# A change to a kernel

A Trainium2 kernel in raw Bass. Each change is traced through the code before it is run; then its result is given, and at the end why.

## The inputs

From the reference program:

~~~python
D_MODEL = 1024
BATCH = 1
SEQ = 512
DEPTH = 2
CTX_LEN = 256
GRID_W = 64
N_EVEN = (DEPTH + 1) // 2
N_ODD = DEPTH // 2
EPS = 1e-6
N_MOD = 6
D_FF = 4 * D_MODEL
C_HYENA = D_MODEL // 2
HYENA_ORDER = 2
HYENA_SHORT_W = 3
N_BANDS = 16
FILTER_EMB = 1 + 2 * N_BANDS
FILTER_HIDDEN = 64
DECAY_MIN = math.log(100.0) / 1.5
DECAY_MAX = math.log(100.0) / 0.3
DIFF_HEAD_DIM = 64
DIFF_V_DIM = 2 * DIFF_HEAD_DIM
DIFF_HEADS = (D_MODEL // 2) // DIFF_V_DIM
C_DIFF = DIFF_HEADS * DIFF_V_DIM
QK_WIDTH = DIFF_HEADS * 2 * DIFF_HEAD_DIM
HY_WIDTH = 3 * C_HYENA
D_EVEN_IN = HY_WIDTH + 2 * QK_WIDTH + C_DIFF
EVEN_SPLITS = (HY_WIDTH, HY_WIDTH + QK_WIDTH, HY_WIDTH + 2 * QK_WIDTH)
KV_START = HY_WIDTH + QK_WIDTH
ROPE_AXIS = DIFF_HEAD_DIM // 2
ROPE_BASE = 10000.0
Q_BLOCK = 128
D_RNN = 1280
RG_BLOCKS = 16
RG_BS = D_RNN // RG_BLOCKS
RG_CONV_W = 4
RG_CONV_LEFT = 2
RG_C = 8.0
kernel_name = 'hybrid_hyena_diffattn_rglru_dit'
~~~

The reference program's inputs, by name, type and shape:

~~~text
x: float32 [1, 512, 1024]
c: float32 [1, 1024]
ctx: float32 [1, 256, 1024]
c_ctx: float32 [1024]
ada_w: float32 [2, 1024, 6144]
ada_b: float32 [2, 6144]
norm1_g: float32 [2, 1024]
norm2_g: float32 [2, 1024]
mlp_w1: float32 [2, 1024, 4096]
mlp_w2: float32 [2, 4096, 1024]
final_g: float32 [1024]
ev_w_in: float32 [1, 1024, 3072]
ev_w_out: float32 [1, 1024, 1024]
hy_short_w: float32 [1, 3, 1536]
hy_short_b: float32 [1, 1536]
hy_f_w1: float32 [1, 33, 64]
hy_f_b1: float32 [1, 64]
hy_f_w2: float32 [1, 64, 64]
hy_f_b2: float32 [1, 64]
hy_f_w3: float32 [1, 64, 2048]
hy_f_b3: float32 [1, 2048]
hy_f_freq: float32 [1, 64]
hy_f_decay: float32 [1, 2, 2, 512]
hy_bias: float32 [1, 2, 512]
df_lq1: float32 [1, 64]
df_lk1: float32 [1, 64]
df_lq2: float32 [1, 64]
df_lk2: float32 [1, 64]
df_subln_g: float32 [1, 128]
od_w_in: float32 [1, 1024, 2560]
od_w_out: float32 [1, 1280, 1024]
rg_conv_w: float32 [1, 4, 1280]
rg_conv_b: float32 [1, 1280]
rg_wa: float32 [1, 2, 16, 80, 80]
rg_ba: float32 [1, 2, 1280]
rg_wx: float32 [1, 2, 16, 80, 80]
rg_bx: float32 [1, 2, 1280]
rg_lam: float32 [1, 2, 1280]
~~~

## The kernel

This version passes the check below. Parts that the changes do not touch are left out, as marked.

~~~python
import math
from contextlib import ExitStack
import numpy as np
import concourse.bass as bass
from concourse import mybir
F32 = mybir.dt.float32
F32R = mybir.dt.float32r
ALU = mybir.AluOpType
ACT = mybir.ActivationFunctionType
AX = mybir.AxisListType
P = 128
D = 1024
KT = D // P
LAT, CTX = 512, 256
TOK = LAT + CTX
TT = TOK // P
LT, CT = LAT // P, CTX // P
EPS = 1e-6
CH = 512
CHT = CH // P
HEADS = 4
HD = 64
DFF = 4096
DR = 1280
RT = DR // P
RB = 80
NCHUNK = 4
WCOLS = 256
RING = 4
LAM_INIT = 0.8 - 0.6 * math.exp(-0.3 * 0)
ADA_BLOCKS = 6 * D // WCOLS
# ... lines 32 to 42 left out
U_MLP0 = U_EVOUT + 8
U_ODIN = U_MLP0 + 64
# ... lines 45 to 50 stand in the diff
for _name, _n, _by in (("xt", KT, "a"), ("khat", 24, "a"), ("hyv", 4, "d"), ("v", 4, "a"), ("hyx", 8, "d"), ("qk", 8, "a"),
                       ("inv0", 4, "d"), ("inv1", 4, "d"), ("wout", KT, "d"),
                       ("mlp0", 0, "")):
    TILES[_name] = len(_order)
# ... lines 55 to 57 left out
    TILES[_name] = len(_order)
# ... lines 59 to 70 left out
FREED = []
# ... lines 72 to 81 left out
COL = {}
# ... lines 83 to 87 left out
CHUNK_T = 5
RECTS = []
PAIRS = []
for _b in range(8):
    _cuts = sorted({RB * _b, RB * (_b + 1)} | {128 * k for k in range(6) if RB * _b < 128 * k < RB * (_b + 1)})
    _parts = list(zip(_cuts[:-1], _cuts[1:]))
    for _r in _parts:
        for _c in _parts:
            RECTS.append((_b, _r[0], _r[1], _c[0], _c[1]))
            _pair = (_c[0] // 128, _r[0] // 128)
            if _pair not in PAIRS:
# ... lines 99 to 104 stand in the diff
    for n in (LAT, CTX):
# ... lines 106 to 130 left out
def backbone(nc, A, out):
    C = {n: A[n] for n in A if n.startswith("k_")}
    with ExitStack() as ctx:
        def sb(name, shape, at=ctx, dt=F32):
            return at.enter_context(nc.sbuf_tensor(name, shape, dt))
        def sem(name):
            return ctx.enter_context(nc.semaphore(name))
        XT = sb("XT", [P, KT, TOK])
        ring = sb("ring", [P, RING, KT * WCOLS])
        ident = sb("ident", [P, P])
        ones = sb("ones", [P, P])
# ... lines 142 to 145 left out
        rs = sb("rs", [P, TOK])
        tmpA = sb("tmpA", [P, 2, TOK])
# ... lines 148 to 153 stand in the diff
        with ExitStack() as s:
# ... lines 155 to 166 left out
            decay = sb("decay", [P, 2048], s)
# ... lines 168 to 174 stand in the diff
            with ExitStack() as s2:
# ... lines 176 to 179 left out
        with ExitStack() as s:
            vt = sb("vt", [P, TT, CH], s)
            qk = sb("qk", [P, 8, TOK], s)
# ... lines 183 to 190 left out
            with ExitStack() as s2:
                osb = sb("osb", [P, HEADS, TOK], s2)
                E = sb("E", [P, 4, TOK], s2)
                Am = sb("Am", [P, 2, TOK], s2)
                aT = sb("aT", [P, TT, TOK], s2)
                mx = sb("mx", [P, 48], s2)
# ... lines 197 to 199 left out
        with ExitStack() as s:
            sb("keep_vt", [P, TT, CH], s)
            con_lat = sb("con_lat", [P, 2, LT, LAT], s)
            con_ctx = sb("con_ctx", [P, 2, CT, CTX], s)
            KR = 2
            kring = sb("kring", [P, KR, 2, CH], s)
            pt = sb("pt", [P, 4, CH], s)
# ... lines 207 to 212 stand in the diff
            sb("keep_osb2", [P, HEADS, TOK], s)
            ws_o = sb("ws_o", [P, 2, 2, KT * P], s, F32R)
        with ExitStack() as s:
# ... lines 216 to 218 left out
            araw = sb("araw", [P, KT * WCOLS], s)
            aacc1 = sb("aacc1", [P, 2, WCOLS], s)
        with ExitStack() as s:
            gel = sb("gel", [P, RT, LAT], s)
            xc = sb("xc", [P, RT, TOK], s)
# ... lines 224 to 227 left out
                WG = sb("WG", [P, 2, 2, NP_, P], s2)
                Rg = sb("Rg", [P, CHUNK_T, TOK], s2)
                Ig = sb("Ig", [P, CHUNK_T, TOK], s2)
                Tg = sb("Tg", [P, CHUNK_T, TOK], s2)
                a2 = tmpA
                hs = sb("hs", [P, CHUNK_T, LAT], s2)
                hctx = sb("hctx", [P, CTX], s2)
# ... lines 235 to 247 left out
        ring2 = ring
        def unit_ws(u):
            for first, w in ((U_MLP1, ws_m), (U_ODOUT, ws_g), (U_ODIN, ws_d), (U_MLP0, ws_m), (U_EVOUT, ws_o),
                             (U_EVIN, ws_e)):
# ... lines 252 to 257 stand in the diff
        wl_ready = sem("wl_ready")
        ada_used = [sem("ada_used_dve"), sem("ada_used_pe")]
        ada_in = sem("ada_in")
        ada_sum = sem("ada_sum")
        arow_full = sem("arow_full")
        arow_ready = sem("arow_ready")
        arow_turned = sem("arow_turned")
# ... lines 265 to 270 left out
        ld_x12 = sem("ld_x12")
# ... lines 272 to 276 left out
        acc_full = sem("acc_full")
        acc_free = {"a": sem("acc_free_act"), "d": sem("acc_free_dve")}
# ... lines 279 to 289 left out
        ada_full = sem("ada_full")
# ... lines 291 to 316 left out
        s_full = sem("s_full")
        nmx_ready = sem("nmx_ready")
        exp_done = sem("exp_done")
        a_ready = sem("a_ready")
        at_full = sem("at_full")
        at_ready = sem("at_ready")
        o_full = sem("o_full")
        o_copied = sem("o_copied")
        osq_ready = sem("osq_ready")
        oss_full = sem("oss_full")
        oms_ready = sem("oms_ready")
        orms_ready = sem("orms_ready")
        on_ready = sem("on_ready")
        o_ready = sem("o_ready")
# ... lines 331 to 334 left out
        h_ready = sem("h_ready")
# ... lines 336 to 341 stand in the diff
        sig_ready = sem("sig_ready")
        tg_ready = sem("tg_ready")
        a_gate = sem("a_gate")
        bsq_ready = sem("bsq_ready")
        b_root = sem("b_root")
        hh_ready = sem("hh_ready")
        yo_ready = sem("yo_ready")
# ... lines 349 to 353 left out
        dve_chain = sem("dve_chain")
        ot_sent = [sem(f"ot_sent{i}") for i in range(2)]
        def col(name, m=0):
            i, at, _ = COL[name]
            return cols[:, i, at + m:at + m + 1]
        def colrange(name, a, n):
            i, at, _ = COL[name]
            return cols[:, i, at + a:at + a + n]
        def lat_ctx(both):
            return ((0, 0, LAT), (1, LAT, TOK)) if both else ((0, 0, LAT),)
        block = ctx.enter_context(nc.Block())
        @block.sync
        def _(sp):
# ... lines 367 to 408 left out
            sp.wait_ge(acc_full, TILES["hyv"])
            for i in range(KS):
                sp.wait_ge(kst_out[i], 16 * len(range(i, 24, KS)))
# ... lines 412 to 414 left out
            for j in range(12):
                load_block(B_EVIN + j, view(A["ev_w_in"][0], EVIN_COLS[j] * WCOLS))
                if j >= 6 and j % 2 == 0:
# ... lines 418 to 428 stand in the diff
                if n >= KR:
                    sp.wait_ge(y_ready, n - KR + 1)
                sp.dma_start(kring[:, n % KR, :, :], khat[n // TT, n % TT]).then_inc(k_in[n % KR], 16)
            for j in range(4):
                load_block(B_EVOUT + j, view(A["ev_w_out"][0], j * WCOLS))
# ... lines 434 to 472 stand in the diff
            for t in range(LT):
# ... lines 474 to 478 left out
        def _(pe):
            def claim(n, i=None, per=0):
                if n >= 2:
                    by, k = FREED[n - 2]
                    pe.wait_ge(acc_free[by], k if i is None else i * per + k)
# ... lines 484 to 528 left out
            def ada_pair(x):
                b = 2 * x + 1
                arrived(b)
                if x >= 1:
                    pe.wait_ge(arow_ready, x)
                for k in range(KT):
                    last = pe.matmul(M[0:2, 2, 0:WCOLS], silu_c[:, k, :], ring[:, b % RING, k * WCOLS:(k + 1) * WCOLS],
                                     start=(k == 0), stop=(k == KT - 1))
                last.then_inc(ada_used[1], 1)
            def ada_finish(x):
                pe.wait_ge(arow_ready, x + 1)
                for m in range(2):
                    at = 4 * (2 * x + 1) + 2 * m
                    last = pe.transpose(M[:, 3, at:at + 2], arow[0:2, m * P:(m + 1) * P], ident[0:2, 0:2])
                last.then_inc(arow_turned, 1)
                pe.wait_ge(ada_sum, x + 1)
                ada_columns(2 * x, aacc0).then_inc(ada_full, 1)
# ... lines 546 to 548 left out
            kn = TILES["khat"]
# ... lines 550 to 556 stand in the diff
                        c0 = (2 * o + f) * CH
# ... lines 558 to 564 stand in the diff
                        for part, src in ((0, hsum), (1, hdif)):
                            claim(kn)
                            for t in range(nt):
# ... lines 568 to 573 stand in the diff
                pe.wait_ge(sq_added, KT * norms[0])
                for _, a, z in lat_ctx(both):
                    last = pe.matmul(Mf[:, a:z], ones[:, :], rs[:, a:z], start=True, stop=True)
# ... lines 577 to 623 left out
            def flip(u):
                h, t = units[u]
                pe.wait_ge(a_ready, u + 1)
                if u >= 1:
                    pe.wait_ge(at_ready, u)
                for k in range(0 if t < LT else LT, TT):
                    last = pe.transpose(Mf[:, 1024 + k * P:1024 + (k + 1) * P], Am[:, u % 2, k * P:(k + 1) * P], ident[:, :])
                last.then_inc(at_full, 1)
            def values(h):
# ... lines 633 to 639 stand in the diff
                for k in range(LT, TT):
# ... lines 641 to 646 stand in the diff
                if u >= 1:
# ... lines 648 to 660 stand in the diff
                pe.wait_ge(vt_ready, TT * (2 * o + 1))
# ... lines 662 to 685 left out
            for j in range(KT):
# ... lines 687 to 689 left out
                project(n, U_EVOUT + j, mixr, ready=(mix_lo, lambda k: k + 1) if j == 0 else None
                        ).then_inc(acc_full, 1)
            def mlp(u0, n0, layer, both):
                h0 = 32 * layer
                ada = 0
                with pe.Fori(0, NCHUNK) as i:
                    for j in range(16):
                        split(u0 + j, i, 16)
# ... lines 698 to 704 stand in the diff
            def mlp_ready(n):
# ... lines 706 to 711 left out
            for j in range(2 * RT):
# ... lines 713 to 715 left out
                project(n, U_ODIN + j, xo, both=(j >= RT), ready=(hl_ready, lambda k: 2 * KT + k + 1) if j == 0 else None
                        ).then_inc(acc_full, 1)
# ... lines 718 to 724 stand in the diff
                        for g in range(2):
                            claim(n)
                            for x, p in enumerate(mine):
                                for _, a, z in lat_ctx(True):
# ... lines 729 to 731 left out
                            last.then_inc(acc_full, 1)
# ... lines 733 to 751 left out
        def _(act):
            chain = [0]
            def link(ins):
                chain[0] += 1
                ins.then_inc(act_chain, 1)
                act.wait_ge(act_chain, chain[0])
            def full(n, i=None, per=0):
                act.wait_ge(acc_full, n + 1 if i is None else i * per + n + 1)
# ... lines 760 to 773 left out
            def hi_unit(u, i=None, per=0):
# ... lines 775 to 779 left out
                if u >= 2:
                    old = UNIT_TILE[u - 2] + 1
                    act.wait_ge(acc_full, old if i is None else i * 16 + old)
                act.activation(w[:, u % 2, 0, 0:kt * P].rearrange("p (k n) -> p k n", k=kt), raw, ACT.Copy
                               ).then_inc(wh_ready, 1)
            kn = 0
            for o in range(2):
                for t in range(TT):
                    u = o * TT + t
                    act.wait_ge(sp_ready, 1)
                    if u >= 1:
# ... lines 791 to 800 stand in the diff
                    if kn >= KS:
                        act.wait_ge(kst_out[kn % KS], 16 * (kn // KS))
                    act.activation(kst[:, kn % KS, :], acc[:, n % 2, 0:CH], ACT.Copy,
# ... lines 804 to 809 stand in the diff
                shift = 24 * which
                for k in range(KT):
# ... lines 812 to 815 left out
                    act.activation(tmpA[:, k % 2, 0:w], XT[:, k, 0:w], ACT.Square).then_inc(sq_ready, 1)
                act.wait_ge(ms_ready, i + 1)
                act.activation(rs[:, 0:w], rs[:, 0:w], ACT.Sqrt).then_inc(rms_ready, 1)
# ... lines 819 to 867 left out
            def exps(u):
                for j in range(2):
# ... lines 870 to 872 left out
                    if g >= 4:
                        act.wait_ge(a_ready, (g - 4) // 2 + 1)
                    act.activation(E[:, g % 4, a:TOK], acc[:, j, a:TOK], ACT.Exp, bias=nmx[:, g:g + 1],
                                   scale=HD ** -0.5, accum_out=sm[:, g:g + 1]).then_inc(exp_done, 1)
            def take_turned(u):
# ... lines 878 to 880 left out
                if t == 0 and h >= 1:
# ... lines 882 to 887 stand in the diff
                if u >= 1:
                    take_turned(u - 1)
                    if (u - 1) % TT == TT - 1:
# ... lines 891 to 910 stand in the diff
                hi_unit(U_EVOUT + j)
            def mlp(n0, r0, both):
                w = TOK if both else LAT
                u0 = U_MLP0 if both else U_MLP1
                with act.Fori(0, NCHUNK) as i:
                    hi_unit(u0, i)
                    hi_unit(u0 + 1, i)
                    for j in range(8):
                        full(n0 + j, i, 16)
                        if j >= 2:
                            act.wait_ge(h2_ready, i * 8 + r0 + j - 1)
# ... lines 922 to 936 left out
            for j in range(2 * RT):
                n = TILES["g"] + j
                full(n)
                if j < RT:
                    act.activation(gel[:, j, :], acc[:, n % 2, 0:LAT], ACT.Gelu_apprx_tanh
                                   ).then_inc(acc_free["a"], 1)
                else:
                    act.activation(xc[:, j - RT, :], acc[:, n % 2, 0:TOK], ACT.Identity,
                                   scale=col("conv_w", RT + j), bias=col("conv_b", j - RT)).then_inc(u_mid, 1)
# ... lines 946 to 980 stand in the diff
                hi_unit(U_ODOUT + j)
            act.wait_ge(acc_free["d"], FREED[TILES["odout"] + KT - 1][1])
            normalise(3, xm, 1, 1, both=False)
            mlp(TILES["mlp1"], 32, False)
            act.wait_ge(acc_free["d"], FREED[TILES["out"] - 1][1])
# ... lines 986 to 995 left out
        def _(dve):
            chain = [0]
            def link(ins):
                chain[0] += 1
                ins.then_inc(dve_chain, 1)
                dve.wait_ge(dve_chain, chain[0])
            def full(n, i=None, per=0):
                dve.wait_ge(acc_full, n + 1 if i is None else i * per + n + 1)
# ... lines 1004 to 1028 left out
            dve.scalar_tensor_tensor(spl[:, 0, :], lam, -1.0, lam, ALU.mult, ALU.max).then_inc(sp_in, 1)
# ... lines 1030 to 1035 left out
            for m in range(19, 0, -2):
                link(dve.tensor_tensor(spl[:, 3, :], spl[:, 3, :], spl[:, 2, :], ALU.mult))
                link(dve.tensor_scalar(spl[:, 3, :], spl[:, 3, :], 1.0 / m, None, ALU.add))
# ... lines 1039 to 1047 stand in the diff
                link(dve.tensor_reduce(lams[:, i:i + 1], lamt[:, 2 * i, :], AX.X, ALU.add))
            dve.sem_inc(lam_arg, 1)
# ... lines 1050 to 1052 left out
            dve.tensor_scalar(lams[:, 3:4], col("subln"), 1.0 - LAM_INIT, None, ALU.mult).then_inc(sp_ready, 1)
            def modulation(l):
                src = M[:, 3, 0:96].rearrange("p (m c) -> p m c", c=2)
# ... lines 1056 to 1063 left out
            def ada_products(w, dst, step, then):
                for k in range(KT):
                    for c in range(2):
                        src = w[:, k * WCOLS:(k + 1) * WCOLS]
                        if k == 0:
                            last = dve.tensor_scalar(dst[:, c, :], src, silu_c[:, k, c:c + 1], None, ALU.mult)
                        else:
                            last = dve.scalar_tensor_tensor(dst[:, c, :], src, silu_c[:, k, c:c + 1], dst[:, c, :],
                                                            ALU.mult, ALU.add)
                    if k < KT - 1:
                        step(last, k)
                last.then_inc(then, 1)
            dve.wait_ge(silu_ready, 1)
# ... lines 1077 to 1089 stand in the diff
                    dve.wait_ge(h_env, u + 1)
                    if t == 0 and o == 1:
                        dve.wait_ge(acc_full, TILES["khat"] + 12)
                    dve.tensor_tensor(he[:, 0, :, :], M[:, 0:2, :], env[:, 0, :, :], ALU.mult).then_inc(h_used, 1)
                    dve.wait_ge(h_used, u + 1)
                    if t in (0, LT):
                        link(dve.memset(he[0:1, 0, 1, :], 0.0))
                        link(dve.tensor_tensor(he[0:1, 0, 0, :], he[0:1, 0, 0, :], hyb[0:1, o * CH:(o + 1) * CH],
                                               ALU.add))
# ... lines 1099 to 1104 stand in the diff
                for k in range(KT):
                    dve.wait_ge(sq_ready, i * KT + k + 1)
                    if k == 0:
                        dve.tensor_copy(rs[:, 0:w], tmpA[:, 0, 0:w]).then_inc(sq_added, 1)
                    else:
                        dve.wait_ge(sq_added, i * KT + k)
                        dve.tensor_tensor(rs[:, 0:w], rs[:, 0:w], tmpA[:, k % 2, 0:w], ALU.add).then_inc(sq_added, 1)
                dve.wait_ge(ss_full, i + 1)
                dve.tensor_scalar(rs[:, 0:w], Mf[:, 0:w], 1.0 / D, EPS, ALU.mult, ALU.add).then_inc(ms_ready, 1)
# ... lines 1114 to 1133 left out
            def taps(n, dst, mid, name, tiles, j, left, width):
# ... lines 1135 to 1137 left out
                for x, (tap, a, z) in enumerate(todo):
                    d = tap - left
                    lo, hi = (a - d, z) if d < 0 else (a, z - d)
                    ins = dve.scalar_tensor_tensor(dst[:, lo:hi], acc[:, n % 2, lo + d:hi + d],
# ... lines 1142 to 1144 left out
                    else:
                        ins.then_inc(acc_free["d"], 1)
# ... lines 1147 to 1150 left out
            for j in range(8):
                dve.wait_ge(swap_full, j + 1)
                if j >= 1:
                    dve.wait_ge(rope_done, j)
# ... lines 1155 to 1160 stand in the diff
                for j in range(2):
# ... lines 1162 to 1169 left out
                link(dve.tensor_scalar(E[:, g + 1, a:TOK], E[:, g + 1, a:TOK], rec[:, 2 * u + 1:2 * u + 2],
                                       lams[:, 2:3], ALU.mult, ALU.mult))
                if u >= 2:
# ... lines 1173 to 1187 stand in the diff
                    dve.wait_ge(fwd_full, g + 1)
                    dve.wait_ge(k_in[g % KR], 16 * (g // KR + 1))
                    if f == 0 and o == 1:
                        dve.wait_ge(acc_full, TILES["inv0"] + 4)
# ... lines 1192 to 1214 left out
            def mlp(n0, layer, both):
# ... lines 1216 to 1218 left out
                with dve.Fori(0, NCHUNK) as i:
                    dve.wait_ge(acc_free["d"], i * 8 + k)
                    ada = 0
                    for j in range(16):
# ... lines 1223 to 1237 left out
                        if layer == 0 and j in ADA_AFTER:
# ... lines 1239 to 1249 left out
                            dve.sem_inc(ada_used[0], 1)
# ... lines 1251 to 1257 left out
            dve.wait_ge(ada1_summed, ADA_BLOCKS)
            modulation(1)
            dve.wait_ge(mod_ready, 2)
# ... lines 1261 to 1297 stand in the diff
            mlp(TILES["mlp1"], 1, False)
            normalise(4, 1, 0, both=False, final=True)
        @block.gpsimd
        def _(pool):
            def lo_unit(u, i=None):
                _, raw = unit_raw(u)
# ... lines 1304 to 1309 left out
            def lo_stream(i, dst, both=True):
                w = TOK if both else LAT
                for k in range(KT):
                    pool.wait_ge(hi_ready, i * KT + k + 1)
# ... lines 1314 to 1324 stand in the diff
            for j in range(2, 24):
                lo_unit(U_EVIN + j)
            for k in range(KT):
                pool.wait_ge(mix_hi, k + 1)
                src = Z[:, k, :] if k < 4 else osb[:, k - 4, :]
                pool.tensor_tensor(mixr[:, 1, k, :], src, mixr[:, 0, k, :].bitcast(F32), ALU.subtract
                                   ).then_inc(mix_lo, 1)
# ... lines 1332 to 1340 stand in the diff
            for j in range(2, 2 * RT):
                lo_unit(U_ODIN + j)
            for k in range(RT):
# ... lines 1344 to 1366 left out
~~~

## The check

Each version is built for the chip and then run in the instruction-level simulator with its race detector on. The run must end, and the outputs must be finite and agree with the reference within bounds. A version can fail by a data race, a semaphore race, a deadlock, NaN or inf, wrong values, a read of memory that it has not written, or a refusal by the build. The simulator fills memory that was never written with NaN and refuses most reads of bytes that still belong to an earlier tile.

## Change 1, to the kernel above

~~~diff
--- before.py
+++ after.py
@@ -45,6 +45,7 @@
 U_ODOUT = U_ODIN + 20
 U_MLP1 = U_ODOUT + 8
 ADA_PER_CHUNK = ADA_BLOCKS // NCHUNK
+ADA_LOAD = (1, 4, 6, 8, 12, 14)
 ADA_AFTER = (1, 3, 5, 9, 11, 13)
 TILES = {}
 _order = []
@@ -99,6 +100,8 @@
                 PAIRS.append(_pair)
 PAIRS.sort()
 NP_ = len(PAIRS)
+GATE_TILES = [(ch, d, m) for ch in range(2) for d in range(2) for m in range(CHUNK_T)]
+GROUPS = [GATE_TILES[a:a + n] for q in range(4) for a, n in ((5 * q, 3), (5 * q + 3, 2))]
 def constants():
     out = {}
     feats = []
@@ -148,6 +151,7 @@
         tmpB = sb("tmpB", [P, 2, TOK])
         lams = sb("lams", [P, 4])
         spl = sb("spl", [P, 8, 20])
+        gbias = sb("gbias", [P, 2, 20])
         acc = ctx.enter_context(nc.psum_tensor("acc", [P, 2, 1024], F32))
         M = ctx.enter_context(nc.psum_tensor("M", [P, 4, 512], F32))
         Mf = M[:, :, :].rearrange("p a b -> p (a b)")
@@ -168,7 +172,8 @@
             hyb = sb("hyb", [1, 1024], s)
             env = sb("env", [P, 1, 2, CH], s)
             he = sb("he", [P, 1, 2, CH], s)
-            KS = 6
+            KS = 4
+            env0 = sb("env0", [P, NP_ * P], s)
             kst = sb("kst", [P, KS, CH], s)
             aacc0 = sb("aacc0", [P, 2, WCOLS], s)
             arow = sb("arow", [2, WCOLS], s)
@@ -207,6 +212,7 @@
             sb("keep_osb", [P, HEADS, TOK], s)
             Y = sb("Y", [P, 2, TT, CH], s)
             Z = sb("Z", [P, 4, TOK], s)
+            sb("keep_stats", [P, 4 * 48], s)
             x12 = sb("x12", [P, 8, TOK], s)
         with ExitStack() as s:
             mixr = sb("mixr", [P, 2, KT, TOK], s, F32R)
@@ -252,6 +258,7 @@
                 if u >= first:
                     return w
         khat = nc.dram_tensor("khat", (2, TT, P, 2, CH), F32, kind="Internal").ap()
+        wgd = nc.dram_tensor("wgd", (2, P, 2, 2, NP_, P), F32, kind="Internal").ap()
         x12d = nc.dram_tensor("x12d", (8, P, TOK), F32, kind="Internal").ap()
         w_in = [sem(f"w_in{i}") for i in range(RING)]
         wh_ready = sem("wh_ready")
@@ -336,6 +343,7 @@
         g_ready = sem("g_ready")
         ld_wg = sem("ld_wg")
         wg_zero = sem("wg_zero")
+        wg_built = sem("wg_built")
         sp_exp = sem("sp_exp")
         sp_ready = sem("sp_ready")
         sp_in = sem("sp_in")
@@ -418,11 +426,11 @@
                     for x in range(4 * (j // 2 - 3), 4 * (j // 2 - 3) + 4) if j <= 8 else ():
                         sp.wait_ge(acc_free["d"], FREED[TILES["hyx"] + x][1])
                         sp.dma_start(x12d[x], stg[:, x % 4, :]).then_inc(x_out[x % 4], 16)
-            sp.wait_ge(o_ready, HEADS)
-            sp.wait_ge(o_full, HEADS)
             for i in range(4):
                 sp.wait_ge(x_out[i], 32)
+            sp.wait_ge(acc_full, TILES["qk"] + 8)
             sp.dma_start(x12[:, :, :], x12d.rearrange("c p n -> p c n")).then_inc(ld_x12, 16)
+            sp.wait_ge(o_full, HEADS)
             sp.dma_start(con_lat[:, :, :, :], C["k_con_lat"].rearrange("s k p n -> p s k n")).then_inc(ld_con, 16)
             sp.dma_start(con_ctx[:, :, :, :], C["k_con_ctx"].rearrange("s k p n -> p s k n")).then_inc(ld_con, 16)
             for n in range(2 * TT):
@@ -434,39 +442,23 @@
             def mlp_stream(b0, layer):
                 if layer:
                     sp.wait_ge(wl_ready, U_MLP1)
-                adas = A["ada_w"][1].rearrange("(k p) (c n) -> c p k n", p=P, n=WCOLS)
                 w1, w2 = A["mlp_w1"][layer], A["mlp_w2"][layer]
                 w1c = w1.rearrange("(k p) (c n) -> c p k n", p=P, n=WCOLS)
                 w2c = w2.rearrange("(c k p) n -> c p k n", p=P, k=KT)
                 with sp.Fori(0, NCHUNK) as i:
                     for j in range(4):
                         load_block(b0 + j, w1c[bass.ds(i * 4 + j, 1)].rearrange("c p k n -> p (c k) n"), i, 16)
-                        if layer == 0 and j < 3:
-                            ada_block(adas, i, j)
                     for j in range(4):
                         src = w2c[bass.ds(i, 1)].rearrange("c p k n -> p (c k) n")[:, :, j * WCOLS:(j + 1) * WCOLS]
                         load_block(b0 + 4 + j, src, i, 16)
-                        if layer == 0 and j < 3:
-                            ada_block(adas, i, 3 + j)
-            def ada_block(adas, i, x):
-                sp.wait_ge(ada_used[0], i * ADA_PER_CHUNK + ADA_BLOCKS // 2 + x)
-                sp.dma_start(araw[:, :].rearrange("p (k n) -> p k n", k=KT),
-                             adas[bass.ds(i * ADA_PER_CHUNK + x, 1)].rearrange("c p k n -> p (c k) n")
-                             ).then_inc(ada_in, 16)
             sp.wait_ge(acc_full, TILES["wout"] + KT)
             mlp_stream(B_MLP0, 0)
             for j in range(10):
                 load_block(B_ODIN + j, view(A["od_w_in"][0], j * WCOLS))
             for ch in range(2):
-                sp.wait_ge(wg_zero, 1)
-                if ch:
-                    sp.wait_ge(acc_full, TILES["gates"] + 20)
-                for g, w in enumerate((A["rg_wa"], A["rg_wx"])):
-                    for b, r0, r1, c0, c1 in RECTS:
-                        p = PAIRS.index((c0 // P, r0 // P))
-                        src = w[0, :, 8 * ch + b, r0 - RB * b:r1 - RB * b, c0 - RB * b:c1 - RB * b]
-                        dst = WG[r0 % P:r0 % P + r1 - r0, :, g, p, c0 % P:c0 % P + c1 - c0]
-                        sp.dma_start(dst, src.rearrange("d r c -> r d c")).then_inc(ld_wg, 16)
+                sp.wait_ge(wg_built, 16 * (2 + 4 * len(RECTS)))
+                sp.wait_ge(acc_full, TILES["gates"] + 20 * ch)
+                sp.dma_start(WG[:, :, :, :, :], wgd[ch]).then_inc(ld_wg, 16)
             for j in range(8):
                 load_block(B_ODOUT + j, view(A["od_w_out"][0], j * P, P, 0, RT))
             mlp_stream(B_MLP1, 1)
@@ -550,7 +542,6 @@
             for o in range(2):
                 for t in range(TT):
                     u = o * TT + t
-                    ada_pair(u)
                     if u >= 1:
                         pe.wait_ge(h_used, u)
                     for f in range(2):
@@ -558,7 +549,6 @@
                         last = pe.matmul(M[:, f, :], h2aug[:, t * P:(t + 1) * P], w3b[:, c0:c0 + CH],
                                          start=True, stop=True)
                     last.then_inc(h_mm, 1)
-                    ada_finish(u)
                 pe.wait_ge(h_sumdif, (o + 1) * TT)
                 for tab, nt, t0 in ((fil_lat, LT, 0), (fil_ctx, CT, LT)):
                     for m in range(nt):
@@ -568,6 +558,10 @@
                                 last = pe.matmul(acc[:, kn % 2, 0:CH], tab[:, part, t, m * P:(m + 1) * P],
                                                  src[:, t0 + t, :], start=(t == 0), stop=(t == nt - 1))
                             last.then_inc(acc_full, 1)
+                            if part == 0:
+                                ada_pair((kn - TILES["khat"]) // 2)
+                            else:
+                                ada_finish((kn - TILES["khat"]) // 2)
                             kn += 1
             def sum_squares(both=True):
                 norms[0] += 1
@@ -633,7 +627,7 @@
                 pe.wait_ge(at_ready, TT * (h + 1))
                 pe.wait_ge(vt_ready, 2 * TT)
                 if h >= 1:
-                    pe.wait_ge(o_copied, h)
+                    pe.wait_ge(oms_ready, h)
                 for k in range(TT):
                     v = V[:, k, h * P:(h + 1) * P]
                     last = pe.matmul(M[:, 0, :], v, aT[:, k, 0:LAT], start=(k == 0), stop=(k == TT - 1))
@@ -641,6 +635,11 @@
                     last = pe.matmul(M[:, 1, 0:CTX], V[:, k, h * P:(h + 1) * P], aT[:, k, LAT:TOK],
                                      start=(k == LT), stop=(k == TT - 1))
                 last.then_inc(o_full, 1)
+            def head_squares(h):
+                pe.wait_ge(osq_ready, h + 1)
+                for _, a, z in lat_ctx(True):
+                    last = pe.matmul(Mf[:, a:z], ones[:, :], tmpA[:, h % 2, a:z], start=True, stop=True)
+                last.then_inc(oss_full, 1)
             for u in range(len(units) + 1):
                 if u < len(units):
                     scores(u)
@@ -648,13 +647,9 @@
                     flip(u - 1)
                     if units[u - 1][1] == TT - 1:
                         values(units[u - 1][0])
-            for h in range(HEADS):
-                pe.wait_ge(osq_ready, h + 1)
-                if h >= 2:
-                    pe.wait_ge(oms_ready, h - 1)
-                for _, a, z in lat_ctx(True):
-                    last = pe.matmul(acc[:, h % 2, a:z], ones[:, :], E[:, h, a:z], start=True, stop=True)
-                last.then_inc(oss_full, 1)
+                if u >= TT + 1 and u % TT == 1:
+                    head_squares(u // TT - 1)
+            head_squares(HEADS - 1)
             pe.wait_ge(ld_con, 32)
             pe.wait_ge(oms_ready, HEADS)
             for o in range(2):
@@ -698,7 +693,7 @@
                         claim(n0 + j, i, 8)
                         ready = (h2_ready, lambda k: i * 8 + h0 + k + 1) if j == 8 else None
                         project(n0 + j, u0 + j, xm if j < 8 else hT, both=both, ready=ready).then_inc(acc_full, 1)
-                        if layer == 0 and j in ADA_AFTER:
+                        if layer == 0 and j - 2 in ADA_AFTER:
                             pe.wait_ge(ada_sum, i * ADA_PER_CHUNK + ADA_BLOCKS // 2 + ada + 1)
                             ada_columns(ada, aacc1, i).then_inc(ada1_summed, 1)
                             ada += 1
@@ -718,7 +713,7 @@
             pe.wait_ge(acc_free["d"], FREED[TILES["g"] + 2 * RT - 1][1])
             n = TILES["gates"]
             for ch in range(2):
-                pe.wait_ge(ld_wg, 16 * 2 * len(RECTS) * (ch + 1))
+                pe.wait_ge(ld_wg, 16 * (ch + 1))
                 for d in range(2):
                     for m in range(CHUNK_T):
                         mine = [p for p, (c, _) in enumerate(PAIRS) if c == m]
@@ -791,10 +786,6 @@
                         act.wait_ge(h_sumdif, u)
                     act.activation(env[:, 0, :, :].rearrange("p a b -> p (a b)"), decay[:, o * 2 * CH:(o + 1) * 2 * CH],
                                    ACT.Exp, scale=negt[:, t:t + 1]).then_inc(h_env, 1)
-                    act.wait_ge(ada_used[1], u + 1)
-                    if u >= 1:
-                        act.wait_ge(arow_turned, u)
-                    act.activation(arow[:, :], M[0:2, 2, 0:WCOLS], ACT.Copy).then_inc(arow_ready, 1)
                 for m in range(12):
                     n = TILES["khat"] + kn
                     full(n)
@@ -804,6 +795,12 @@
                                    scale=1.0 / (LAT if m < 8 else CTX)).then_inc(kst_ready, 1)
                     act.wait_ge(kst_ready, kn + 1)
                     act.sem_inc(acc_free["a"], 1)
+                    if m % 2 == 0:
+                        x = kn // 2
+                        act.wait_ge(ada_used[1], x + 1)
+                        if x >= 1:
+                            act.wait_ge(arow_turned, x)
+                        act.activation(arow[:, :], M[0:2, 2, 0:WCOLS], ACT.Copy).then_inc(arow_ready, 1)
                     kn += 1
             def normalise(i, dst, layer, which, both=True, final=False):
                 w = TOK if both else LAT
@@ -882,6 +879,9 @@
                     act.wait_ge(o_full, h)
                 src = Mf[:, 1024 + k0 * P:1024 + TOK].rearrange("p (k q) -> p k q", q=P)
                 act.activation(aT[:, k0:TT, t * P:(t + 1) * P], src, ACT.Copy).then_inc(at_ready, 1)
+            def head_root(h):
+                act.wait_ge(oms_ready, h + 1)
+                act.activation(rs[:, :], rs[:, :], ACT.Sqrt).then_inc(orms_ready, 1)
             for u in range(HEADS * TT + 1):
                 if u < HEADS * TT:
                     exps(u)
@@ -891,20 +891,17 @@
                         h = (u - 1) // TT
                         act.wait_ge(o_full, h + 1)
                         act.activation(osb[:, h, :], Mf[:, 0:TOK], ACT.Copy).then_inc(o_copied, 1)
-            for h in range(HEADS):
-                act.wait_ge(o_copied, h + 1)
-                act.wait_ge(a_ready, HEADS * TT)
-                act.activation(E[:, h, :], osb[:, h, :], ACT.Square).then_inc(osq_ready, 1)
-            for h in range(HEADS):
-                act.wait_ge(oms_ready, h + 1)
-                act.activation(rs[:, :], rs[:, :], ACT.Sqrt).then_inc(orms_ready, 1)
-                act.wait_ge(on_ready, h + 1)
-                act.activation(osb[:, h, :], osb[:, h, :], ACT.Copy, scale=lams[:, 3:4]).then_inc(o_ready, 1)
+                        act.wait_ge(o_copied, h + 1)
+                        act.activation(tmpA[:, h % 2, :], osb[:, h, :], ACT.Square).then_inc(osq_ready, 1)
+                if u > TT and u % TT == 2:
+                    head_root(u // TT - 1)
+            head_root(HEADS - 1)
             take_turned_channels(vt, 2 * TT)
             act.wait_ge(acc_full, TILES["inv1"] + 4)
             for k in range(HEADS):
                 act.wait_ge(acc_free["d"], FREED[TILES["inv1"] + k][1])
                 act.activation(mixr[:, 0, k, :], Z[:, k, :], ACT.Copy).then_inc(mix_hi, 1)
+            act.wait_ge(on_ready, HEADS)
             for k in range(HEADS):
                 act.activation(mixr[:, 0, 4 + k, :], osb[:, k, :], ACT.Copy).then_inc(mix_hi, 1)
             for j in range(KT):
@@ -946,35 +943,38 @@
                 if j + 2 < 2 * RT:
                     hi_unit(U_ODIN + j + 2)
             n = TILES["gates"]
-            q = 0
-            for ch in range(2):
-                for d in range(2):
-                    for m in range(CHUNK_T):
-                        t = CHUNK_T * ch + m
-                        if q >= 1:
-                            act.wait_ge(hh_ready, CHUNK_T * (q - 1) + m + 1)
-                        for dst, bias in ((Rg, "ba"), (Ig, "bx")):
-                            full(n)
-                            act.activation(dst[:, m, :], acc[:, n % 2, 0:TOK], ACT.Sigmoid,
-                                           bias=col(bias, d * RT + t)).then_inc(acc_free["a"], 1)
-                            n += 1
-                    act.wait_ge(acc_free["a"], FREED[n - 1][1])
-                    for m in range(CHUNK_T):
-                        v = d * RT + CHUNK_T * ch + m
-                        act.activation(Tg[:, m, :], Rg[:, m, :], ACT.Tanh, scale=spl[:, 6, v:v + 1]
-                                       ).then_inc(tg_ready, 1)
-                        x = CHUNK_T * q + m
-                        if x >= 2:
-                            act.wait_ge(bsq_ready, x - 1)
-                        act.activation(a2[:, x % 2, :], Rg[:, m, :], ACT.Exp, scale=spl[:, 7, v:v + 1]
-                                       ).then_inc(sig_ready, 1)
-                        act.activation(Rg[:, m, :], Rg[:, m, :], ACT.Exp, scale=spl[:, 5, v:v + 1]
-                                       ).then_inc(a_gate, 1)
-                    for m in range(CHUNK_T):
-                        act.wait_ge(bsq_ready, CHUNK_T * q + m + 1)
-                        act.activation(Tg[:, m, :], Tg[:, m, :], ACT.Sqrt).then_inc(b_root, 1)
-                    q += 1
+            for group in GROUPS:
+                for ch, d, m in group:
+                    x = GATE_TILES.index((ch, d, m))
+                    v = d * RT + CHUNK_T * ch + m
+                    if x >= CHUNK_T:
+                        act.wait_ge(hh_ready, x - CHUNK_T + 1)
+                    for dst, bias in ((Rg, 0), (Ig, 1)):
+                        full(n)
+                        act.activation(dst[:, x % CHUNK_T, :], acc[:, n % 2, 0:TOK], ACT.Tanh, scale=0.5,
+                                       bias=gbias[:, bias, v:v + 1]).then_inc(acc_free["a"], 1)
+                        n += 1
+                act.wait_ge(acc_free["a"], FREED[n - 1][1])
+                for ch, d, m in group:
+                    x = GATE_TILES.index((ch, d, m))
+                    v = d * RT + CHUNK_T * ch + m
+                    r = Rg[:, x % CHUNK_T, :]
+                    act.activation(Tg[:, x % CHUNK_T, :], r, ACT.Tanh, scale=spl[:, 6, v:v + 1],
+                                   bias=spl[:, 6, v:v + 1]).then_inc(tg_ready, 1)
+                    if x >= 2:
+                        act.wait_ge(bsq_ready, x - 1)
+                    act.activation(a2[:, x % 2, :], r, ACT.Exp, scale=spl[:, 7, v:v + 1], bias=spl[:, 7, v:v + 1]
+                                   ).then_inc(sig_ready, 1)
+                    act.activation(r, r, ACT.Exp, scale=spl[:, 5, v:v + 1], bias=spl[:, 5, v:v + 1]
+                                   ).then_inc(a_gate, 1)
+                for ch, d, m in group:
+                    x = GATE_TILES.index((ch, d, m))
+                    act.wait_ge(bsq_ready, x + 1)
+                    act.activation(Tg[:, x % CHUNK_T, :], Tg[:, x % CHUNK_T, :], ACT.Sqrt, scale=0.25
+                                   ).then_inc(b_root, 1)
             for k in range(RT):
+                if k == 0:
+                    act.wait_ge(hh_ready, 4 * CHUNK_T)
                 act.wait_ge(yo_ready, RT)
                 act.activation(gelr[:, 0, k, :], gel[:, k, :], ACT.Copy).then_inc(mix_hi, 1)
             for j in range(KT):
@@ -1039,9 +1039,11 @@
             link(dve.scalar_tensor_tensor(spl[:, 3, :], spl[:, 3, :], 2.0, spl[:, 1, :], ALU.mult, ALU.mult))
             link(dve.tensor_scalar(spl[:, 4, :], lam, -1.0, 0.0, ALU.mult, ALU.max))
             link(dve.tensor_tensor(spl[:, 4, :], spl[:, 4, :], spl[:, 3, :], ALU.add))
-            link(dve.tensor_scalar(spl[:, 5, :], spl[:, 4, :], -8.0, None, ALU.mult))
-            link(dve.tensor_scalar(spl[:, 6, :], spl[:, 4, :], 8.0, None, ALU.mult))
-            link(dve.tensor_scalar(spl[:, 7, :], spl[:, 4, :], -16.0, None, ALU.mult))
+            link(dve.tensor_scalar(spl[:, 5, :], spl[:, 4, :], -4.0, None, ALU.mult))
+            link(dve.tensor_scalar(spl[:, 6, :], spl[:, 4, :], 4.0, None, ALU.mult))
+            link(dve.tensor_scalar(spl[:, 7, :], spl[:, 4, :], -8.0, None, ALU.mult))
+            link(dve.tensor_scalar(gbias[:, 0, :], colrange("ba", 0, 20), 0.5, None, ALU.mult))
+            link(dve.tensor_scalar(gbias[:, 1, :], colrange("bx", 0, 20), 0.5, None, ALU.mult))
             dve.wait_ge(ld_lam, 64)
             for i in range(2):
                 link(dve.tensor_tensor(lamt[:, 2 * i, :], lamt[:, 2 * i, :], lamt[:, 2 * i + 1, :], ALU.mult))
@@ -1077,13 +1079,6 @@
             for o in range(2):
                 for t in range(TT):
                     u = o * TT + t
-                    b = 2 * u
-                    dve.wait_ge(w_in[b % RING], 16 * (b // RING + 1))
-                    if u >= 1:
-                        dve.wait_ge(ada_full, u)
-                    ada_products(ring[:, b % RING, :], aacc0, lambda ins, k: link(ins), ada_sum)
-                    dve.wait_ge(ada_sum, u + 1)
-                    dve.sem_inc(ada_used[0], 1)
                     if u == 0:
                         dve.wait_ge(acc_full, KT)
                     dve.wait_ge(h_mm, u + 1)
@@ -1099,6 +1094,14 @@
                     link(dve.tensor_tensor(hsum[:, t, :], he[:, 0, 0, :], he[:, 0, 1, :], ALU.add))
                     dve.tensor_tensor(hdif[:, t, :], he[:, 0, 0, :], he[:, 0, 1, :], ALU.subtract
                                       ).then_inc(h_sumdif, 1)
+                for x in range(o * TT, (o + 1) * TT):
+                    b = 2 * x
+                    dve.wait_ge(w_in[b % RING], 16 * (b // RING + 1))
+                    if x >= 1:
+                        dve.wait_ge(ada_full, x)
+                    ada_products(ring[:, b % RING, :], aacc0, lambda ins, k: link(ins), ada_sum)
+                    dve.wait_ge(ada_sum, x + 1)
+                    dve.sem_inc(ada_used[0], 1)
             def normalise(i, layer, which, both=True, final=False):
                 w = TOK if both else LAT
                 shift = 24 * which
@@ -1155,6 +1158,16 @@
                 link(dve.tensor_tensor(tmpB[:, 0, 0:LAT], M[:, j % 2, :], sinT[:, :], ALU.mult))
                 link(dve.tensor_tensor(qk[:, j, 0:LAT], qk[:, j, 0:LAT], cosT[:, :], ALU.mult))
                 dve.tensor_tensor(qk[:, j, 0:LAT], qk[:, j, 0:LAT], tmpB[:, 0, 0:LAT], ALU.add).then_inc(rope_done, 1)
+            def head_mean(h):
+                dve.wait_ge(oss_full, h + 1)
+                if h >= 1:
+                    dve.wait_ge(on_ready, h)
+                dve.tensor_scalar(rs[:, :], Mf[:, 0:TOK], 1.0 / P, EPS, ALU.mult, ALU.add).then_inc(oms_ready, 1)
+            def head_norm(h):
+                dve.wait_ge(orms_ready, h + 1)
+                link(dve.reciprocal(rs[:, :], rs[:, :]))
+                link(dve.tensor_tensor(osb[:, h, :], osb[:, h, :], rs[:, :], ALU.mult))
+                dve.tensor_scalar(osb[:, h, :], osb[:, h, :], lams[:, 3:4], None, ALU.mult).then_inc(on_ready, 1)
             dve.wait_ge(rope_done, 8)
             for u in range(HEADS * TT):
                 a = 0 if u % TT < LT else LAT
@@ -1173,15 +1186,12 @@
                     dve.wait_ge(at_full, u - 1)
                 dve.scalar_tensor_tensor(Am[:, u % 2, a:TOK], E[:, g, a:TOK], rec[:, 2 * u:2 * u + 1],
                                          E[:, g + 1, a:TOK], ALU.mult, ALU.add).then_inc(a_ready, 1)
-            for h in range(HEADS):
-                dve.wait_ge(oss_full, h + 1)
-                if h >= 1:
-                    dve.wait_ge(on_ready, h)
-                dve.tensor_scalar(rs[:, :], acc[:, h % 2, 0:TOK], 1.0 / P, EPS, ALU.mult, ALU.add
-                                  ).then_inc(oms_ready, 1)
-                dve.wait_ge(orms_ready, h + 1)
-                link(dve.reciprocal(rs[:, :], rs[:, :]))
-                dve.tensor_tensor(osb[:, h, :], osb[:, h, :], rs[:, :], ALU.mult).then_inc(on_ready, 1)
+                if u > TT and u % TT == 1:
+                    head_mean(u // TT - 1)
+                if u > TT and u % TT == 3:
+                    head_norm(u // TT - 1)
+            head_mean(HEADS - 1)
+            head_norm(HEADS - 1)
             for o in range(2):
                 for f in range(TT):
                     g = o * TT + f
@@ -1261,37 +1271,37 @@
             normalise(2, 1, 0)
             for j in range(RT):
                 taps(TILES["x"] + j, xc[:, j, :], 12 + j + 1, "conv_w", RT, j, 2, 4)
-            dve.memset(WG[:, :, :, :, :], 0.0).then_inc(wg_zero, 1)
-            q = 0
-            for ch in range(2):
-                for d in range(2):
-                    for m in range(CHUNK_T):
-                        x = CHUNK_T * q + m
-                        dve.wait_ge(sig_ready, x + 1)
-                        dve.scalar_tensor_tensor(Tg[:, m, :], a2[:, x % 2, :], 1.0, Tg[:, m, :], ALU.add, ALU.mult
-                                                 ).then_inc(bsq_ready, 1)
-                        link(dve.tensor_tensor(Ig[:, m, :], Ig[:, m, :], xc[:, CHUNK_T * ch + m, :], ALU.mult))
-                    for m in range(CHUNK_T):
-                        x = CHUNK_T * q + m
-                        dve.wait_ge(b_root, x + 1)
-                        dve.wait_ge(a_gate, x + 1)
-                        link(dve.tensor_tensor(Ig[:, m, :], Ig[:, m, :], Tg[:, m, :], ALU.mult))
-                        if d == 0:
-                            link(dve.tensor_tensor_scan(hctx[:, :], Rg[:, m, LAT:TOK], Ig[:, m, LAT:TOK], 0.0,
-                                                        ALU.mult, ALU.add))
-                            link(dve.tensor_tensor_scan(hs[:, m, :], Rg[:, m, 0:LAT], Ig[:, m, 0:LAT],
-                                                        hctx[:, CTX - 1:CTX], ALU.mult, ALU.add))
-                            dve.sem_inc(hh_ready, 1)
-                        else:
-                            link(dve.tensor_tensor_scan(hctx[:, ::-1], Rg[:, m, LAT:TOK][:, ::-1],
-                                                        Ig[:, m, LAT:TOK][:, ::-1], 0.0, ALU.mult, ALU.add))
-                            link(dve.tensor_tensor_scan(Tg[:, m, 0:LAT][:, ::-1], Rg[:, m, 0:LAT][:, ::-1],
-                                                        Ig[:, m, 0:LAT][:, ::-1], hctx[:, 0:1], ALU.mult, ALU.add))
-                            link(dve.tensor_tensor(hs[:, m, :], hs[:, m, :], Tg[:, m, 0:LAT], ALU.add))
-                            dve.sem_inc(hh_ready, 1)
-                            t = CHUNK_T * ch + m
-                            dve.tensor_tensor(gel[:, t, :], gel[:, t, :], hs[:, m, :], ALU.mult).then_inc(yo_ready, 1)
-                    q += 1
+            for group in GROUPS:
+                for ch, d, m in group:
+                    x = GATE_TILES.index((ch, d, m))
+                    s = x % CHUNK_T
+                    dve.wait_ge(sig_ready, x + 1)
+                    dve.scalar_tensor_tensor(Tg[:, s, :], a2[:, x % 2, :], 1.0, Tg[:, s, :], ALU.add, ALU.mult
+                                             ).then_inc(bsq_ready, 1)
+                    link(dve.scalar_tensor_tensor(Ig[:, s, :], Ig[:, s, :], 1.0, xc[:, CHUNK_T * ch + m, :],
+                                                  ALU.add, ALU.mult))
+                for ch, d, m in group:
+                    x = GATE_TILES.index((ch, d, m))
+                    s = x % CHUNK_T
+                    t = CHUNK_T * ch + m
+                    dve.wait_ge(b_root, x + 1)
+                    dve.wait_ge(a_gate, x + 1)
+                    link(dve.tensor_tensor(Ig[:, s, :], Ig[:, s, :], Tg[:, s, :], ALU.mult))
+                    if d == 0:
+                        link(dve.tensor_tensor_scan(hctx[:, :], Rg[:, s, LAT:TOK], Ig[:, s, LAT:TOK], 0.0,
+                                                    ALU.mult, ALU.add))
+                        dve.tensor_tensor_scan(hs[:, m, :], Rg[:, s, 0:LAT], Ig[:, s, 0:LAT],
+                                               hctx[:, CTX - 1:CTX], ALU.mult, ALU.add).then_inc(hh_ready, 1)
+                        dve.wait_ge(hh_ready, x + 1)
+                    else:
+                        link(dve.tensor_tensor_scan(hctx[:, ::-1], Rg[:, s, LAT:TOK][:, ::-1],
+                                                    Ig[:, s, LAT:TOK][:, ::-1], 0.0, ALU.mult, ALU.add))
+                        link(dve.tensor_tensor_scan(Tg[:, s, 0:LAT][:, ::-1], Rg[:, s, 0:LAT][:, ::-1],
+                                                    Ig[:, s, 0:LAT][:, ::-1], hctx[:, 0:1], ALU.mult, ALU.add))
+                        dve.tensor_tensor(hs[:, m, :], hs[:, m, :], Tg[:, s, 0:LAT], ALU.add).then_inc(hh_ready, 1)
+                        dve.wait_ge(hh_ready, x + 1)
+                        dve.tensor_tensor(gel[:, t, :], gel[:, t, :], hs[:, m, :], ALU.mult).then_inc(yo_ready, 1)
+                        dve.wait_ge(yo_ready, CHUNK_T * ch + m + 1)
             for m in range(KT):
                 residual(TILES["odout"] + m, m, 1, 16, False)
             normalise(3, 1, 1, both=False)
@@ -1314,11 +1324,26 @@
                     pool.wait_ge(y_full, i * KT + k + 1)
                     pool.tensor_tensor(dst[:, 1, k, 0:w], tmpB[:, k % 2, 0:w], dst[:, 0, k, 0:w].bitcast(F32),
                                        ALU.subtract).then_inc(hl_ready, 1)
+            pool.memset(env0[:, :], 0.0).then_inc(wg_zero, 1)
+            pool.wait_ge(wg_zero, 1)
+            for ch in range(2):
+                pool.dma_start(wgd[ch].rearrange("p d g n c -> p (d g n c)").rearrange("p (a b) -> p a b", a=4),
+                               env0[:, :].rearrange("p (a b) -> p a b", a=1).broadcast_to([P, 4, NP_ * P])
+                               ).then_inc(wg_built, 16)
+            pool.wait_ge(wg_built, 32)
             for n in range(24):
                 o, r = divmod(n, 12)
                 f, part = divmod(r, 2)
                 pool.wait_ge(kst_ready, n + 1)
                 pool.dma_start(khat[o, f, :, part, :], kst[:, n % KS, :]).then_inc(kst_out[n % KS], 16)
+                for x in range(n * 4 * len(RECTS) // 24, (n + 1) * 4 * len(RECTS) // 24):
+                    ch, g, x = x // (2 * len(RECTS)), x // len(RECTS) % 2, x % len(RECTS)
+                    b, r0, r1, c0, c1 = RECTS[x]
+                    w = (A["rg_wa"], A["rg_wx"])[g]
+                    p = PAIRS.index((c0 // P, r0 // P))
+                    src = w[0, :, 8 * ch + b, r0 - RB * b:r1 - RB * b, c0 - RB * b:c1 - RB * b]
+                    dst = wgd[ch, r0 % P:r0 % P + r1 - r0, :, g, p, c0 % P:c0 % P + c1 - c0]
+                    pool.dma_start(dst, src.rearrange("d r c -> r d c")).then_inc(wg_built, 16)
             lo_unit(U_EVIN)
             lo_unit(U_EVIN + 1)
             lo_stream(0, xn)
@@ -1332,9 +1357,16 @@
             for j in range(KT):
                 lo_unit(U_EVOUT + j)
             lo_stream(1, xm)
+            adas = A["ada_w"][1].rearrange("(k p) (c n) -> c p k n", p=P, n=WCOLS)
             with pool.Fori(0, NCHUNK) as i:
                 for j in range(16):
                     lo_unit(U_MLP0 + j, i)
+                    if j in ADA_LOAD:
+                        x = ADA_LOAD.index(j)
+                        pool.wait_ge(ada_used[0], i * ADA_PER_CHUNK + ADA_BLOCKS // 2 + x)
+                        pool.dma_start(araw[:, :].rearrange("p (k n) -> p k n", k=KT),
+                                       adas[bass.ds(i * ADA_PER_CHUNK + x, 1)].rearrange("c p k n -> p (c k) n")
+                                       ).then_inc(ada_in, 16)
             lo_unit(U_ODIN)
             lo_unit(U_ODIN + 1)
             lo_stream(2, xo)
~~~

### Trace

1. Diff in order.
- `ADA_LOAD`, `GATE_TILES`, `GROUPS`: schedule lists.
- `gbias` (160 B); `KS` 6 to 4; `env0` of `NP_ * P`; `keep_stats` pad; DRAM `wgd`; semaphore `wg_built`.
- SP: `x12` load moved ahead of `o_full`; `o_ready` wait dropped; layer-1 ada loads leave for Pool; WG filled by one DMA per `ch`.
- PE: `ada_pair`/`ada_finish` move among the khat tiles; `head_squares` inside attention on M banks 0-1; ada sums two tiles later; new `ld_wg` count.
- ACT: arow copy moved, `head_root`, squares into `tmpA`, Tanh gates in groups.
- DVE: halved `spl`, `gbias`, ada products after the h units, `head_mean`/`head_norm`, grouped gates, no WG memset.
- Pool: `env0` memset, `wgd` fill, 80 rectangle DMAs, ada loads.

2. Shapes. Blocks of 80 over 640 cross 128, 256, 384 and 512, so PAIRS holds 5 diagonal plus 8 off-diagonal: NP_ = 13. RECTS is 4·4 + 4 = 20. `wgd[ch]` has 2·2·13·128 = 6656 elements a partition, which is 4 · 1664, and `env0` is 1664 wide. The broadcast matches. `env0` costs 6656 B, `KS` returns 4096 B: net growth 2560 B. The scope total cannot be formed.

3. Does `wgd` come up complete? Pool waits `wg_zero` 1, issues two fills, and waits `wg_built` 32, the full count of both. Rectangles run from 80n//24 to 80(n+1)//24, covering 0..79; the tuple's right side is evaluated before `x` is rebound. They hit disjoint rows and columns of a pair. SP waits 16·(2+80) = 1312, the full total, so shared increments cannot let it pass early. Closed.

4. WG in SBUF lost its memset. Its full-tile DMA writes every byte. SP first waits `acc_full` at `TILES["gates"]`, after every odd-in matmul, so PE has read xo and its weights, and ACT and Pool wrote those before PE. For `ch` = 1 it waits gates+20, after half of 40 tiles. PE waits `ld_wg` 16, then 32; the second DMA is issued only after PE passed the first. PE still waits on `acc_free["d"]` for xc.

5. Ring of `kst`: DMA n uses slot n%4, ACT waits `16 * (kn // KS)`, SP waits 16·6 per slot. 24/4 = 6 agrees.

6. Can the moved ada work deadlock? o=0: DVE does six h units, then x=0..5. PE runs h units 0..5, waits `h_sumdif` 6, then tile 0, `ada_pair(0)`, tile 1, `ada_finish(0)`. ACT after tile 0 waits `ada_used[1]` 1 and copies arow. `ada_finish(0)` needs `arow_ready` 1 and `ada_sum` 1, the DVE product. DVE x=1 needs `ada_full` 1. x=5 ends on tile 11; DVE then enters o=1 with `h_mm` 7, which PE issues next. x=11 ends on tile 23. Bank 2 is rewritten only after `arow_ready` x, arow only after `arow_turned` x. SP's ring issue order is in lines left out, so whether a filter table queues behind an ada block cannot be read here.

7. Attention, 24 units. PE `values(0)` at u=6 gives `o_full` 1; ACT at u=6 copies and squares head 0; PE u=7 `head_squares(0)`; DVE u=7 `head_mean(0)`; ACT u=8 `head_root(0)`; DVE u=9 `head_norm(0)`. ACT's `exps(8)` needs the row maximum of DVE unit 8, reached after `head_mean(0)`. No cycle. `values(1)` at u=12 waits `oms_ready` 1, so DVE has left banks 0-1. Flips use columns 1024..1791, banks 2-3. The last head: `values(3)` at u=24, square at ACT u=24, then squares, mean, root and norm after the loops.

8. `tmpA[:, h % 2, :]` for h=2: ACT has waited `o_full` 3, issued after `head_squares(1)`, and the Trainium skill's TensorE section says matmuls complete in program order. `rs` is rewritten only after `on_ready` h. ACT copies osb after `on_ready` 4. These close.

9. Moved x12 load. After vt, the later scope lays con_lat 16384, con_ctx 4096, kring 8192, pt 8192 to 36864; keep_osb to 49152; Y to 73728; Z to 86016; keep_stats 768 to 86784. Attention, with osb at the kept place, has osb to 49152, E to 61440, Am to 67584, aT to 86016, and mx with presumably three more stats (hidden lines) 768 B to 86784. x12 then starts just past them. Below it, the projection's xn and weights were read by PE by `acc_full` qk+8. Are cosT and sinT under x12? Rope reads them after that count. Their allocation is left out; an open risk, not a finding.

10. con_lat lands on qk after `o_full` 4: PE's scores precede that in its order. pt may cover stg, whose stores are covered by `x_out` 32 each.

11. MLP ada. DVE j=3 needs load 1, issued by Pool after unit 4. Unit 4 needs tile 2 and ACT's part, neither needing DVE j=3's ada. DVE j=11 needs load 4 after unit 12, which needs tile 10. DVE j=13 needs load 5 after unit 14, needing tile 12; PE between tiles 11 and 12 waits for the ada of DVE j=9. Fine. Next chunk's load 0 waits for DVE j=13. PE sums trail: blocks at j=3,5,7,11,13,15, each before DVE's next block could stall on it. `araw` first load follows `lo_stream(1, xm)`, hence after the even output.

12. Gates. sigmoid(z) = (tanh(z/2)+1)/2, bias halved. Scale and bias of ∓4 and −8 times softplus reproduce 8·s·r and 16·s·r. Sqrt with 0.25 gives half the root, and (T+1)·x supplies the other factor. Values agree.

13. Group slots. x=5 waits `hh_ready` 1, freed by DVE group 0; x=8 waits 4, group 1; x=19 waits 15. Each lies in an earlier group. a2 slot: x=2 waits `bsq_ready` 1. Slot 0's Tg is read by the final add before `hh_ready`. hctx reuse follows `wait_ge(hh_ready, x + 1)`; `yo_ready` reaches 10. `gbias` reads cols with the other parameters; the load wait is left out. Its writes are linked before `sp_ready`.

14. Weighing. No printed line shows a fault. The riskiest new access is the early x12 DMA; `acc_full` at qk+8 together with the 768 B pad closes its visible part, while the rope tables' place is hidden. Second is SP's hidden load order in the filter phase. The forecast is a pass, with a data race as the likeliest alternative.

Verdict before the run: it passes the check (chance of passing: 71 in 100).

### Result

The version passed the check.

## Why change 1 passed

A near version failed with a data race:

~~~text
RaceCondition: Single-core race (core 0)
WRITE(mx) without proper synchronization with prior op WRITE(x12) that updates ld_x12 to 16, but this WRITE only waited on ld_x12 >= 0. The prior op is SDMA packets on HWDGE queue of SP (qSPDynamicHW) engines 0,1,2,3,4,5,6,7,8,9,10,11,12,13,14,15 (#84 on engine 0).
Prior Instruction I-187 :  SP DMACopy wait:S[acc_full]>=56 out=[dt.float32@x12_set:[[6144, 128], [768, 8], [1, 768]]] in=[dt.float32@x12d_set:[[768, 128], [98304, 8], [1, 768]]] queue=qSPDynamicHW mode=Copy oob_is_err=True cce_op=AluOpType.bypass single_packet=False ant_dge_precooked=True  update:S[ld_x12]+=16
[cut]
~~~

From that version to this one:

~~~diff
--- before.py
+++ after.py
@@ -213,4 +213,5 @@
             Y = sb("Y", [P, 2, TT, CH], s)
             Z = sb("Z", [P, 4, TOK], s)
+            sb("keep_stats", [P, 4 * 48], s)
             x12 = sb("x12", [P, 8, TOK], s)
         with ExitStack() as s:
~~~

The easiest place to break was the early `x12` load. SP now waits `sp.wait_ge(acc_full, TILES["qk"] + 8)`, that is 8+24+4+4+8+8 = 56, then writes `x12` while attention runs. The waits `o_ready` and `o_full` no longer precede it, so only separate addresses protect the attention buffers.

Counted from the end of `vt`, the later scope puts `Z` up to 86016 B. In attention, with `osb` at its kept place, `E`, `Am` and `aT` also end at 86016 B, and `mx` comes next. `sb("keep_stats", [P, 4 * 48], s)` adds 768 B, so `x12` starts at 86784 B. That fits `mx` and three more tensors of 48 columns, likely `nmx`, `sm` and `rec`, whose declarations are left out.

The near version differs only by lacking that pad. Its message names WRITE(mx) against the `x12` write by I-187, whose wait is `S[acc_full]>=56`, with `ld_x12` waited only to 0. The rule comes from the message: a write over bytes that a DMA writes must wait for that DMA's completion. The DMA page of the Trainium skill agrees that only the full increment shows that the data landed. The pad removes the overlap, so no wait is needed.

The trace in hindsight. The forecast was right. Step 9 decided it: its sums recount to 86016 B and 86784 B, and it named the 768 B pad as what keeps `x12` past the statistics. Its wait recounts to 56, the value in the message. Step 9 rested on a guess for the three tensors beside `mx` and on the kept place of `osb`; the near run supports the overlap at `mx`. Its doubt over `cosT` and `sinT`, step 6's doubt over SP's hidden load order and step 13's hidden load wait are settled for the check by the pass, not for the chip. Step 10's placing of `stg` stays a guess. No second fault was named.

To carry over. When a DMA load is moved ahead of the waits that ended an earlier scope, add up the offsets of both scopes in bytes and check that the destination overlaps no buffer still in use, small statistics tensors included.
